# A change to a kernel

A Trainium2 kernel in raw Bass. Each change is traced through the code before it is run; then its result is given, and at the end why.

## The inputs

From the reference program:

~~~python
D_MODEL = 1024
BATCH = 1
SEQ = 256
DEPTH = 2
N_MIXERS = 3
CHUNK = 64
D_FF = 2816
LN_EPS = 1e-5
NORM_EPS = 1e-6
DN_ALPHA = (2 * DEPTH) ** 0.25
DN_BETA = (8 * DEPTH) ** -0.25
GLA_HEADS = 4
GLA_DK = D_MODEL // (2 * GLA_HEADS)
GLA_DV = D_MODEL // GLA_HEADS
GLA_KEY = GLA_HEADS * GLA_DK
GLA_VAL = GLA_HEADS * GLA_DV
GLA_RANK = 16
GLA_TAU = 16.0
GLA_SPLITS = (GLA_KEY, GLA_KEY, GLA_VAL, GLA_VAL, GLA_RANK)
RET_HEADS = 4
RET_DK = D_MODEL // RET_HEADS
RET_DV = 2 * D_MODEL // RET_HEADS
RET_KEY = RET_HEADS * RET_DK
RET_VAL = RET_HEADS * RET_DV
RET_SPLITS = (RET_KEY, RET_KEY, RET_VAL, RET_VAL)
ROPE_BASE = 10000.0
SSD_INNER = 2 * D_MODEL
SSD_HEADDIM = 64
SSD_HEADS = SSD_INNER // SSD_HEADDIM
SSD_GROUPS = 4
SSD_HPG = SSD_HEADS // SSD_GROUPS
SSD_STATE = 128
SSD_CONV = 4
SSD_CONV_DIM = SSD_INNER + 2 * SSD_GROUPS * SSD_STATE
SSD_SPLITS = (SSD_INNER, SSD_CONV_DIM, SSD_HEADS)
N_LAYERS_A = len(range(0, DEPTH, N_MIXERS))
DEPTH_2 = 1
HEAD_DIM = 64
def setup_inputs(seed=0):
    out = dict(first_inputs(seed))
    for name, value in second_inputs(seed + 1).items():
        if name != "x":
            out[name + "_2"] = value
    return out
def setup_inputs(seed=0):
    import zlib
    import numpy as np
    out = dict(_drawn_inputs(seed))
    spreads = {}
    factors = {'gla_b_gate': 5.616,
     'gla_norm_g': 8.0,
     'ret_norm_g': 24.624,
     'b_forget_2': 64.0,
     'ln1_b_2': 2.925,
     'ln2_b_2': 2.869}
    for name, (base, spread) in spreads.items():
        noise = np.random.default_rng([zlib.crc32(name.encode()), seed]).standard_normal(out[name].shape)
        drawn = base * np.exp(spread * noise) if base else spread * noise
        out[name] = __import__('jax').numpy.asarray(drawn.astype(out[name].dtype))
    for name, factor in factors.items():
        out[name] = (out[name] * factor).astype(out[name].dtype)
    return out
~~~

## The kernel

This version passes the check below. Parts that the changes do not touch are left out, as marked.

~~~python
from contextlib import ExitStack
import concourse.bass as bass
import numpy as np
from concourse import mybir
F32 = mybir.dt.float32
F32R = mybir.dt.float32r
U32 = mybir.dt.uint32
ALU = mybir.AluOpType
ACT = mybir.ActivationFunctionType
AX_X = mybir.AxisListType.X
P = 128
D = 1024
TOK = 256
TB = TOK // P
KC = D // P
NCOL = 512
TILE = 2048
POOL_COLS = 1024
RING = 3
# ... lines 20 to 22 left out
GLA_HEADS, GLA_DK, GLA_DV, GLA_RANK, GLA_TAU = 4, 128, 256, 16, 16.0
CHUNK = 64
RET_HEADS, RET_DK, RET_DV = 4, 256, 512
HEADS, HEAD_DIM = 8, 64
IDX_HEADS = 16
# ... lines 28 to 53 left out
def build(nc, io):
    ctx = ExitStack()
    with ctx:
        def sb(name, shape, dt=F32, where=ctx):
            return where.enter_context(nc.sbuf_tensor(name, shape, dt))
        def sem(name):
            return ctx.enter_context(nc.semaphore(name))
# ... lines 61 to 82 left out
        xn = sb("normalised", [P, TB, D])
        resid = sb("residual", [P, TB, D])
        ln_rows = sb("ln_rows", [P, 2, D])
        cst = sb("constants", [P, 4, P])
        ident, tri, later_of, ones = (cst[:, i, :] for i in range(4))
        squares = sb("squares", [P, D])
        bank = ctx.enter_context(nc.psum_tensor("psum", [P, 8, NCOL], F32))
        acc = bank[:, 0:4, :]
# ... lines 91 to 93 left out
        as_pair = lambda t: t.rearrange("p (a b) t -> p a (b t)", a=2)
        two = lambda t: t.rearrange("p (c t) -> p c t", c=2)
        with ExitStack() as ph:
            silu_g = sb("silu_gate", [P, 2, TOK], F32, ph)
            gate_up = sb("gate_up", [P, 4, TOK], F32, ph)
            hid = sb("hidden", [P, 4, TOK], F32, ph)
# ... lines 100 to 124 stand in the diff
        with ExitStack() as ph:
            r_qk = sb("ret_qkT", [P, 2, KC, TOK], F32, ph)
            r_v = sb("ret_v", [P, TB, 2 * D], F32R, ph)
            r_g = sb("ret_g", [P, TB, 2 * D], F32, ph)
# ... lines 129 to 134 left out
            with ExitStack() as over:
                r_cst = sb("ret_constants", [P, 2 * TOK + RET_HEADS * CAUSAL], F32, over)
# ... lines 137 to 141 left out
            r_sum = r_g[:, 0, 0:D].rearrange("p (j b t) -> p j b t", j=2, b=2)
# ... lines 143 to 145 left out
        with ExitStack() as ph:
# ... lines 147 to 149 left out
            with ExitStack() as over:
                a_p = sb("att_p", [P, HEADS, CAUSAL], F32, over)
# ... lines 152 to 175 left out
            sig = [as_pair(a_q[:, 1]), as_pair(a_k[:, 1]), squares[:, :].rearrange("p (t c) -> p t c", t=TB), a_v[:, 0]]
# ... lines 177 to 184 left out
        pair_free = [sem("pair_free0"), sem("pair_free1")]
# ... lines 186 to 195 left out
        var_ready, rstd_ready = sem("var_ready"), sem("rstd_ready")
        xn_ready, resid_ready = sem("xn_ready"), sem("resid_ready")
        rows_loaded = sem("rows_loaded")
        turned, turned_hi, operand_ready = sem("turned"), sem("turned_hi"), sem("operand_ready")
# ... lines 200 to 205 stand in the diff
        gla_loaded, ret_loaded, att_loaded = sem("gla_loaded"), sem("ret_loaded"), sem("att_loaded")
# ... lines 207 to 213 stand in the diff
        rot_ready, rope_done = sem("rot_ready"), sem("rope_done")
        rs_ready, rs_decayed = sem("rs_ready"), sem("rs_decayed")
        rs_hi, rs_split, v_split = sem("rs_hi"), sem("rs_split"), sem("v_split")
        ret_o, ret_normed = sem("ret_o"), sem("ret_normed")
# ... lines 218 to 232 left out
        pairs = [work[:, 0:2, :], work[:, 2:4, :]]
        quarter_pair = [pairs[0], pairs[0], pairs[1], pairs[0]]
        ret_hi = lambda c: r_hi2[:, c:c + 2, :] if c < KC else x_hi[:, c - KC:c - KC + 2, :]
        block_acc = lambda tb: acc[:, 2 * tb:2 * tb + 2, :]
# ... lines 237 to 243 left out
        order = ["ln1", "gla", "ln2", "ln3", "ln4", "ret", "ln5", "ln6", "mrg", "ln7"]
# ... lines 245 to 249 left out
        groups = ((1, range(0, 4)), (1, range(4, 8)), (0, range(8)))
        block_cols = lambda tb: slice(P, CAUSAL) if tb else slice(0, P)
        merge = [("gate", 0, 0), ("gate", 0, 1), ("gate", 0, 2), ("up", 0, 0), ("up", 0, 1),
# ... lines 253 to 259 stand in the diff
        ret_count = lambda u: 6 + u // 2
        pair_count = lambda u: 12 if u == 0 else (13 if u < 8 else 14) + u // 2
        block = ctx.enter_context(nc.Block())
        @block.sync
        def _(sp):
            in_parts = lambda n, parts: io["weights"][n].rearrange("p n -> (p n)").rearrange("(k p n) -> k p n", k=parts, p=P)
            first_tile, second_tile = in_parts(0, 4), in_parts(1, 2)
            def load_chunks(g):
                sp.dma_start(x_turned[:, g * NCOL:(g + 1) * NCOL], io["x_turned"][g]).then_inc(chunks_loaded[g], 16)
            def load_quarter(k):
                sp.dma_start(raw[:, 0, k * NCOL:(k + 1) * NCOL], first_tile[k]).then_inc(quarter_loaded[k] if k < 3 else weight_loaded[0], 16)
# ... lines 271 to 277 left out
            sp.dma_start(raw[:, 1, 0:D], second_tile[0]).then_inc(half_loaded, 16)
            load_chunks(3)
            sp.dma_start(raw[:, 1, D:], second_tile[1]).then_inc(weight_loaded[1], 16)
            sp.dma_start(raw[:, 2, :], io["weights"][2]).then_inc(weight_loaded[2], 16)
            sp.dma_start(ident, io["constants"][:, 0, :]).then_inc(ident_loaded, 16)
            rounds = (N_TILES - RING) // RING
            with sp.Fori(0, rounds) as i:
                for n in range(RING, 2 * RING):
                    src = io["weights"][bass.ds(sp.snap(i * RING + n), 1)].rearrange("a p n -> (a p) n")
                    sp.wait_ge(lo_split, i * RING + (n - RING + 1))
                    sp.dma_start(raw[:, n % RING, :], src).then_inc(weight_loaded[n % RING], 16)
# ... lines 289 to 298 left out
        def _(pool):
            step = [0]
            def link(ins):
                step[0] += 1
                ins.then_inc(pool_step, 1)
# ... lines 304 to 311 left out
            def split_lo_piece(n, ln):
                s = slot_of(n)
                pool.wait_ge(piece_hi, ln)
                nc.gpsimd.tensor_tensor(w_lo[:, s, 0:POOL_COLS], raw[:, s, 0:POOL_COLS], w_hi[:, s, 0:POOL_COLS].bitcast(F32),
                                        ALU.subtract).then_inc(piece_split, 1)
            def load_rows(ln):
                for j in range(2):
                    pool.dma_start(ln_rows[:, j, :], io["ln_rows"][2 * (ln - 1) + j:2 * (ln - 1) + j + 1, :]
                                   .to_broadcast([P, D])).then_inc(rows_loaded, 16)
            def residual(tb, alpha):
                nc.gpsimd.tensor_scalar(resid[:, tb, :], xn[:, tb, :], alpha, 0.0, ALU.mult, ALU.add).then_inc(resid_ready, 1)
# ... lines 323 to 382 left out
        def _(act):
# ... lines 384 to 388 left out
            def split_hi(n, i=0, first_piece=False):
                if n >= N_TILES:
                    return
                s = slot_of(n)
                act.wait_ge(weight_loaded[s], i * 16 + 16 * (n // RING + 1))
                if n >= RING:
                    act.wait_ge(weights_used, i * RING + (n - RING + 1))
                if first_piece:
                    nc.scalar.activation(w_hi[:, s, 0:POOL_COLS], raw[:, s, 0:POOL_COLS], ACT.Copy).then_inc(piece_hi, 1)
                whole = slice(POOL_COLS if first_piece else 0, 2 * D)
                nc.scalar.activation(w_hi[:, s, whole], raw[:, s, whole], ACT.Copy).then_inc(hi_split, 1)
# ... lines 400 to 409 left out
            def layer_norm(ln, end):
                for tb in range(TB):
                    act.wait_ge(mean_ready, 2 * (ln - 1) + tb + 1)
                    for b in range(2):
                        cols = slice(b * NCOL, (b + 1) * NCOL)
                        act.wait_ge(evacuated, 4 * (ln - 1) + 2 * tb + b + 1)
                        link(nc.scalar.activation(squares[:, cols], xn[:, tb, cols], ACT.Square, bias=scaled_mean[:, tb:tb + 1],
                                                  scale=D ** -0.5, accum_out=moment[:, tb, b:b + 1]))
# ... lines 418 to 429 left out
            def ffn(n0, f):
# ... lines 431 to 450 left out
                def summed_step(j, i=0):
# ... lines 452 to 456 left out
                    for at, banks in halves_of(j):
                        nc.scalar.activation(gate_up[:, at:at + 2, :], against_lo(banks), ACT.Copy).then_inc(against_lo_copied, 1)
# ... lines 459 to 469 left out
            def against_lo_half(what, half, n, banks, out, scale=1.0):
                if half:
                    act.wait_ge(weights_used, n + 2)
                else:
                    act.wait_ge(half_ready, half_value(what))
                nc.scalar.activation(out, against_lo(banks), ACT.Copy, scale=scale).then_inc(wide_copied, 1)
            def unit(n, u, out, func=ACT.Copy, scale=1.0):
                split_hi(n + 3)
                act.wait_ge(weights_used, n + 2)
                src = pairs[u % 2]
                ins = nc.scalar.activation(out, src, func, scale=scale)
                ins.then_inc(pair_free[u % 2], 1)
                split_hi(n + 4)
            def quarter_hi_first(n, k):
                cols = slice(k * NCOL, (k + 1) * NCOL)
                act.wait_ge((half_loaded if k < 2 else weight_loaded[1]) if n else quarter_loaded[k] if k < 3 else weight_loaded[0], 16)
                nc.scalar.activation(w_hi[:, n, cols], raw[:, n, cols], ACT.Copy).then_inc(first_hi if k < 3 else hi_split, 1)
            def x_hi_first(g):
                act.wait_ge(chunks_loaded[g], 16)
                nc.scalar.activation(x_hi[:, 2 * g:2 * g + 2, :], x_raw[:, 2 * g:2 * g + 2, :], ACT.Copy).then_inc(x_hi_done, 1)
# ... lines 490 to 501 left out
            act.dma_start(g_gain[:, :], io["gla_gain"]).then_inc(gla_loaded, 16)
# ... lines 503 to 505 left out
            nc.scalar.activation(g_tail_parts[:, :, :], g_tail[:, :, :], ACT.Copy).then_inc(tail_hi_done, 1)
            unit(n, 0, g_v[:, :, 0:512])
            act.wait_ge(low_ready, 1)
            nc.scalar.activation(g_low[:, :], acc[:, 0, 0:TOK], ACT.Copy).then_inc(low_copied, 1)
            flat = lambda t: t.rearrange("p h t -> p (h t)")
            unit(n + 2, 1, g_v[:, :, 512:1024])
# ... lines 512 to 527 stand in the diff
                    last = nc.scalar.activation(x_hi[:, 4 * b + half:4 * b + 4:2, tb * P:(tb + 1) * P],
                                                pairs[b][:, tb, :].rearrange("p (c t) -> p c t", c=4)[:, half::2, :],
                                                ACT.Copy, scale=g_gain[:, half:half + 1])
                last.then_inc(turned_hi, 1)
            def gate_copied(u):
                act.wait_ge(pair_free[u % 2], u // 2 + 1)
                act.sem_inc(unit_copied, 1)
            def square_sums(tb):
                for h in range(GLA_HEADS):
                    act.wait_ge(gla_o, 2 * tb + h // 2 + 1)
                    src = acc[:, 2 * tb + h // 2, (h % 2) * GLA_DV:(h % 2 + 1) * GLA_DV]
                    link(nc.scalar.activation(g_junk[:, :], src, ACT.Square,
# ... lines 540 to 542 left out
            nc.scalar.activation(g_r[:, :, 0:512], pairs[0], ACT.Silu).then_inc(pair_free[0], 1)
# ... lines 544 to 551 left out
            nc.scalar.activation(g_r[:, :, 512:1024], pairs[1], ACT.Silu).then_inc(pair_free[1], 1)
# ... lines 553 to 576 left out
            for u in range(5, 8):
                unit(n, u, r_v[:, :, (u - 4) * 512:(u - 3) * 512])
                n += 2
                if u == 6:
                    act.wait_ge(rs_decayed, RET_HEADS)
                    nc.scalar.activation(s_hi, r_s, ACT.Copy).then_inc(rs_hi, 1)
            def quarter_hi(h):
                for b in range(2):
                    act.wait_ge(turned, turns["ret"] + 2 * h + b + 1)
                    nc.scalar.activation(ret_hi(4 * h + 2 * b), two(quarter_pair[h][:, b, :]), ACT.Copy).then_inc(turned_hi, 1)
            for u in range(8, 12):
# ... lines 588 to 591 left out
                nc.scalar.activation(r_g[:, :, (u - 8) * 512:(u - 7) * 512], pairs[u % 2], ACT.Silu).then_inc(pair_free[u % 2], 1)
                act.wait_ge(pair_free[u % 2], ret_count(u))
# ... lines 594 to 633 left out
            def softmax_exp(br, g):
                tb, heads = groups[g]
                act.wait_ge(max_ready, 3 * br + g + 1)
                for h in heads:
                    ins = nc.scalar.activation(a_p[:, h, block_cols(tb)], a_p[:, h, block_cols(tb)], ACT.Exp,
# ... lines 639 to 647 left out
            def stick_abs(r):
                rows = slice(4 * r, 4 * r + 4)
                act.wait_ge(sb_masked, r + 1)
                link(nc.scalar.activation(a_pt[:, rows, :], a_p[:, rows, :], ACT.Abs))
            def stick_small(r):
                rows = slice(4 * r, 4 * r + 4)
                link(nc.scalar.activation(a_pt[:, rows, :], a_pt[:, rows, :], ACT.Exp, scale=-1.0))
            def stick_ln(r):
                rows = slice(4 * r, 4 * r + 4)
# ... lines 657 to 662 left out
            def stick_exp(r):
                rows = slice(4 * r, 4 * r + 4)
                act.wait_ge(sb_t, r + 1)
                nc.scalar.activation(a_p[:, rows, :], a_p[:, rows, :], ACT.Exp).then_inc(sb_exp, 1)
            def gate(j):
# ... lines 668 to 672 left out
                ins = nc.scalar.activation(sig_of(half, b), pairs[u % 2], ACT.Sigmoid)
# ... lines 674 to 684 left out
            rows = HEAD_DIM + IDX_HEADS + HEADS
# ... lines 686 to 794 left out
        def _(dve):
# ... lines 796 to 802 left out
            def split_lo(n, i=0):
                if n >= N_TILES:
                    return
                s = slot_of(n)
                dve.wait_ge(hi_split, i * RING + (n + 1))
                nc.vector.tensor_tensor(w_lo[:, s, :], raw[:, s, :], w_hi[:, s, :].bitcast(F32),
                                        ALU.subtract).then_inc(lo_split, 1)
            def turn_lo(what, hi, lo, banks, swap=0):
                for b in banks:
                    dve.wait_ge(turned_hi, turns[what] + b + 1)
                    pair = lambda t: t[:, 2 * b:2 * b + 2, :]
# ... lines 814 to 890 left out
            def sum_half(what, half, banks, out, scale=1.0):
                dve.wait_ge(wide_copied, copied_value(what, half))
                return nc.vector.scalar_tensor_tensor(out=out, in0=against_hi(banks), scalar=scale, in1=out, op0=ALU.mult, op1=ALU.add)
            def ffn(n0, f):
                j0 = f * FFN_STEPS
                def hidden(j, up, i=0):
                    dve.wait_ge(silu_done, i * 3 + j + 1)
                    nc.vector.tensor_tensor(hid[:, 0:2, :], silu_g[:, :, :], up, ALU.mult).then_inc(hid_done, 1)
                def hidden_lo(j, slot, src, i=0):
                    dve.wait_ge(hid_hi_done, i * 3 + j + 1)
                    nc.vector.tensor_tensor(hid_lo[:, 2 * slot:2 * slot + 2, :], src,
                                            hid_hi[:, 2 * slot:2 * slot + 2, :].bitcast(F32),
                                            ALU.subtract).then_inc(hid_ready, 1)
# ... lines 904 to 907 left out
                def last_step(j, n):
                    split_lo(n + 2)
                    sum_half(f"ffn{f}", 0, pairs[0], gate_up[:, 0:2, :]).then_inc(last_gate_summed, 1)
# ... lines 911 to 936 left out
            def quarter_lo_first(n, k):
                cols = slice(k * NCOL, (k + 1) * NCOL)
                dve.wait_ge(first_hi if k < 3 else hi_split, 3 * n + k + 1 if k < 3 else n + 1)
                nc.vector.tensor_tensor(w_lo[:, n, cols], raw[:, n, cols], w_hi[:, n, cols].bitcast(F32),
                                        ALU.subtract).then_inc(first_lo if k < 3 else lo_split, 1)
            def x_lo_first(g):
                dve.wait_ge(x_hi_done, g + 1)
                part = lambda t: t[:, 2 * g:2 * g + 2, :]
                nc.vector.tensor_tensor(part(x_lo), part(x_raw), part(x_hi).bitcast(F32), ALU.subtract).then_inc(x_lo_done, 1)
# ... lines 946 to 957 left out
            def tail_lo(lo, whole, hi, count):
                dve.wait_ge(tail_hi_done, count)
                nc.vector.tensor_tensor(lo[:, :, :], whole[:, :, :], hi[:, :, :].bitcast(F32), ALU.subtract).then_inc(tail_ready, 1)
            dve.wait_ge(gla_loaded, 16 * 5)
            dve.wait_ge(tail_hi_done, 1)
# ... lines 963 to 969 stand in the diff
            dve.wait_ge(z_ready, 1)
            for h in range(GLA_HEADS):
                last = nc.vector.tensor_scalar(g_z[:, h, :], acc[:, h, 0:TOK], g_bg[:, h:h + 1], None, ALU.add)
# ... lines 973 to 978 stand in the diff
                                                op0=ALU.min, op1=ALU.subtract))
            for h in range(GLA_HEADS):
                last = nc.vector.tensor_tensor_scan(g_cum[:, h, :], block_keep, g_z[:, h, :], 0.0, ALU.mult, ALU.add)
            link(last)
            cum_b = g_cum[:, :, :].rearrange("p h (b t) -> p (h b) t", t=P)
            nc.vector.tensor_tensor(k_far, g_cum[:, :, P - 1:P].to_broadcast([P, GLA_HEADS, P]), g_cum[:, :, 0:P], ALU.subtract)
# ... lines 985 to 1005 stand in the diff
                head = lambda h: (slice(h * GLA_DV, (h + 1) * GLA_DV), acc[:, 2 * tb + h // 2, (h % 2) * GLA_DV:(h % 2 + 1) * GLA_DV],
# ... lines 1007 to 1018 stand in the diff
                dve.wait_ge(dve_step, step[0])
# ... lines 1020 to 1026 stand in the diff
                    part = lambda t: t[:, 4 * b + half:4 * b + 4:2, tb * P:(tb + 1) * P]
                    last = nc.vector.scalar_tensor_tensor(
                        out=part(x_lo), in0=pairs[b][:, tb, :].rearrange("p (c t) -> p c t", c=4)[:, half::2, :],
                        scalar=g_gain[:, half:half + 1], in1=part(x_hi).bitcast(F32), op0=ALU.mult, op1=ALU.subtract)
# ... lines 1031 to 1049 left out
            def values_lo(u, copied):
                dve.wait_ge(pair_free[u % 2], copied)
                cols = slice(max(u - 4, 0) * NCOL, (max(u - 4, 0) + 1) * NCOL)
                nc.vector.tensor_tensor(v_lo[:, :, cols], pairs[u % 2], r_v[:, :, cols].bitcast(F32), ALU.subtract).then_inc(v_split, 1)
# ... lines 1054 to 1058 left out
            for u in range(4):
                n += 2
                for j in range(2):
                    src = r_sum[:, j]
                    sum_half(f"ret{u + 1}", j, pairs[1 - j], src).then_inc(pair_free[1 - j], 1)
                    dve.wait_ge(pair_free[1 - j], u + 4 + j)
# ... lines 1065 to 1072 left out
            for u in range(5, 8):
# ... lines 1074 to 1077 left out
                if u == 6:
                    dve.wait_ge(rs_hi, 1)
                    nc.vector.tensor_tensor(s_lo, r_s, s_hi.bitcast(F32), ALU.subtract).then_inc(rs_split, 1)
                if u == 5:
                    for h in range(RET_HEADS):
                        dve.wait_ge(rs_ready, h + 1)
                        nc.vector.tensor_tensor(r_s[:, h, :], acc[:, h, 0:CAUSAL], decay[:, h, :],
                                                ALU.mult).then_inc(rs_decayed, 1)
# ... lines 1086 to 1143 left out
            def index_scores(p):
# ... lines 1145 to 1149 left out
                for b in range(2):
                    for i in range(per):
                        h = first + 2 * i + b
                        src = relu[:, p % 2, b * NCOL + i * width:b * NCOL + (i + 1) * width]
# ... lines 1154 to 1164 left out
            def logits(br, g):
# ... lines 1166 to 1174 left out
                for h in heads:
                    b, i = h % 2, (h - heads[0]) // 2
                    src = acc[:, 2 * ((g + br) % 2) + b, i * width:(i + 1) * width]
                    last = nc.vector.tensor_tensor_reduce(
                        out=a_p[:, h, cols], in0=src, in1=a_p[:, h, cols] if br == 0 else causal[:, cols],
                        scale=1.0, scalar=-3.4e38, op0=ALU.add, op1=ALU.max, accum_out=a_max[:, 0, tb, h:h + 1])
# ... lines 1181 to 1206 left out
            def stick_beta(r):
                rows = slice(4 * r, 4 * r + 4)
# ... lines 1209 to 1211 left out
            def stick_logs(r):
                rows = slice(4 * r, 4 * r + 4)
                nc.vector.tensor_tensor(a_p[:, rows, :], a_pt[:, rows, :], a_p[:, rows, :], ALU.subtract).then_inc(sb_l, 1)
            def stick_lo(r):
                dve.wait_ge(sb_hi, r + 1)
                rows = slice(4 * r, 4 * r + 4)
                nc.vector.tensor_tensor(l_lo[:, rows, :], a_p[:, rows, :], l_hi[:, :, :].bitcast(F32), ALU.subtract).then_inc(sb_lo, 1)
            def stick_sum(r):
                dve.wait_ge(sb_later, r + 1)
                rows = slice(4 * r, 4 * r + 4)
# ... lines 1222 to 1392 left out
        def _(pe):
            mm = nc.tensor.matmul
            def three(out, a_hi, a_lo, b_hi, b_lo, start, stop, between=(None, None)):
                if between[0]:
                    between[0]()
                mm(out, a_hi, b_hi, start=start, stop=False, skip_group_check=True)
                if between[1]:
                    between[1]()
                mm(out, a_hi, b_lo, start=False, stop=False, skip_group_check=True)
                return mm(out, a_lo, b_hi, start=False, stop=stop, skip_group_check=True)
# ... lines 1403 to 1412 left out
            def first_unit(n, out, what, turn_second):
                for tb in range(TB):
                    t = slice(tb * P, (tb + 1) * P)
                    for s in range(2):
# ... lines 1417 to 1430 left out
                        def hi_by_lo(last):
                            pe.wait_ge(lo_split, n + s + 1)
                            for c, cols in chunks:
                                ins = mm(out[:, tb, :], x_hi[:, c, t], w_lo[:, slot, cols], start=False,
# ... lines 1435 to 1449 left out
            def tokens_unit(n, out, i=0, between={}):
                for s in range(2):
                    slot = slot_of(n + s)
                    pe.wait_ge(lo_split, i + (n + s + 1))
                    for k in range(4):
                        c = 4 * s + k
                        if c in between:
                            between[c]()
                        cols = slice(k * NCOL, (k + 1) * NCOL)
                        for tb in range(TB):
                            t = slice(tb * P, (tb + 1) * P)
                            last = three(out[:, tb, :], x_hi[:, c, t], x_lo[:, c, t], w_hi[:, slot, cols], w_lo[:, slot, cols],
                                         c == 0, c == KC - 1)
                    last.then_inc(weights_used, 1)
            def features_unit(n, out, i=0, between={}):
# ... lines 1465 to 1491 left out
            def features_halves(n, banks, before, what, plain_second=False, between={}):
                for half in range(2):
                    before[half]()
                    plain = half and plain_second
                    for s in range(2):
                        slot, at = slot_of(n + s), 2 * (2 * half + s)
                        blocks = [(4 * s + k, b, slice(k * NCOL + (2 * half + b) * P, k * NCOL + (2 * half + b + 1) * P))
                                  for k in range(4) for b in range(2)]
                        if at in between:
                            between[at]()
                        if plain:
                            for c, b, cols in blocks:
                                last = three(banks[1][:, 0, b * TOK:(b + 1) * TOK], w_hi[:, slot, cols], w_lo[:, slot, cols],
                                             x_hi[:, c, :], x_lo[:, c, :], c == 0 and b == 0, c == KC - 1)
                        else:
                            if not half:
                                pe.wait_ge(hi_split, n + s + 1)
                            for c, b, cols in blocks:
                                mm(banks[half][:, b, :], w_hi[:, slot, cols], x_both[:, c, :, :].rearrange("p a t -> p (a t)"),
                                   start=c == 0, stop=False, skip_group_check=True)
                            if at + 1 in between:
                                between[at + 1]()
                            if not half:
                                pe.wait_ge(lo_split, n + s + 1)
                            for c, b, cols in blocks:
                                last = mm(banks[half][:, b, 0:TOK], w_lo[:, slot, cols], x_hi[:, c, :],
                                          start=False, stop=c == KC - 1, skip_group_check=True)
                        if half:
                            last.then_inc(weights_used, 1)
                        elif s:
                            last.then_inc(half_ready, 1)
# ... lines 1523 to 1574 left out
            def turn_hidden(j, cols, banks):
                pe.wait_ge(hid_done, j + 1)
                src = hid[:, :, :].rearrange("p c t -> p (c t)")
                for c in range(cols // P):
                    for tb in range(TB):
                        at = (c % 2) * TOK + tb * P
                        ins = nc.tensor.transpose(banks[:, c // 2, at:at + P], src[:, tb * cols + c * P:tb * cols + (c + 1) * P], ident)
# ... lines 1582 to 1584 left out
            def ffn(n0, f):
# ... lines 1586 to 1590 left out
                def step(j, i=0):
# ... lines 1592 to 1602 left out
                    else:
                        features_halves(n0 + 3 * j + 7, pairs, (lambda: pe.wait_ge(gate_summed, summed_before(f, j + 3)),
# ... lines 1605 to 1649 left out
            for c in range(KC):
                for part in (x_hi, x_lo):
                    last = mm(acc[:, 0, 0:TOK], g_tail_parts[:, c, :], part[:, c, :], start=c == 0 and part is x_hi,
                              stop=c == KC - 1 and part is x_lo, skip_group_check=True)
            last.then_inc(low_ready, 1)
            def gate_logits():
                pe.wait_ge(low_copied, 1)
                for h in range(GLA_HEADS):
                    rows = slice(32 * h, 32 * h + 2 * GLA_RANK)
                    last = mm(acc[:, h, 0:TOK], g_wg[rows, :], g_low[rows, :], start=True, stop=True, skip_group_check=True)
                last.then_inc(z_ready, 1)
            def block_scores():
                pe.wait_ge(dec_ready, 1)
                for tb in range(TB):
                    t = slice(tb * P, (tb + 1) * P)
                    for h in range(GLA_HEADS):
                        last = mm(acc[:, 1 + tb, h * P:(h + 1) * P], g_dn[:, h, t], g_up[:, h, t],
                                  start=(h == 0), stop=True, skip_group_check=True)
                    last.then_inc(gs_ready, 1)
                for h in range(GLA_HEADS):
                    last = mm(acc[:, 0, h * P:(h + 1) * P], k_far[:, h, :], q_far[:, h, :],
# ... lines 1671 to 1701 stand in the diff
                         first=True, hooks={(0, 1, 1, 0): lambda: turn_half(1)})
            block_product(N_GLA_OUT + 2, operand_ready, lambda tb, s: turns["gla"] + 2 + tb + 1,
                         [(x_hi, x_lo, c) for c in range(4, 8)], final=2)
            normed_unit(N_FFN1, pairs[0], 2)
# ... lines 1706 to 1710 left out
            def head_scores():
                pe.wait_ge(rope_done, 8)
                for h in range(RET_HEADS):
                    for kb, cols in ((0, slice(0, TOK)), (1, slice(TOK, CAUSAL))):
                        for c in range(2):
                            last = mm(acc[:, h, cols], r_qk[:, 1, 2 * h + c, kb * P:(kb + 1) * P],
# ... lines 1717 to 1731 left out
            def turn_quarter(h):
                pe.wait_ge(mixed, 2 * TB + h + 1)
                for c in range(4):
                    for tb in range(TB):
                        at = (c % 2) * TOK + tb * P
                        ins = nc.tensor.transpose(quarter_pair[h][:, c // 2, at:at + P],
                                                  r_o[:, tb, (4 * h + c) * P:(4 * h + c + 1) * P], ident)
                    if c % 2:
                        ins.then_inc(turned, 1)
            def first_quarter():
                pe.wait_ge(pair_free[0], ret_count(10))
                turn_quarter(0)
            between = {8: {4: lambda: head_outputs(0)}, 11: {4: first_quarter}}
            for u in range(1, RET_UNITS):
                if u < 5:
                    features_halves(n + 2 * u, (pairs[1], pairs[0]), (lambda: u > 1 and pe.wait_ge(pair_free[1], u + 2),
                                                                      lambda: (pe.wait_ge(pair_free[0], u + 3),
                                                                               u == 1 and pe.wait_ge(v_split, 1))), f"ret{u}")
                    continue
                pe.wait_ge(pair_free[u % 2], ret_count(u) - 1)
# ... lines 1752 to 1781 left out
            def unit(u, kind, **between):
                await_pair(u)
                kind(n + 2 * u, pairs[u % 2], **between)
# ... lines 1785 to 1790 left out
            def turn_small():
                pe.wait_ge(small_copied, 1)
                rows = slice(HEAD_DIM, HEAD_DIM + IDX_HEADS + HEADS)
# ... lines 1794 to 1796 left out
            def dots(p):
# ... lines 1798 to 1803 left out
                for i in range(NCOL // width):
                    for b in range(2):
                        h = first + 2 * i + b
                        rows = slice(HEAD_DIM * b, HEAD_DIM * (b + 1))
# ... lines 1808 to 1821 left out
            def key_sums(g):
                tb, heads = groups[g]
                width = TOK if tb else P
                for i in range(len(heads) // 2):
                    for part in range(2):
                        for b in range(2):
                            rows = slice(HEAD_DIM * b, HEAD_DIM * b + HEADS)
# ... lines 1829 to 1832 left out
            def logits(br, g):
                tb, heads = groups[g]
                width = TOK if tb else P
                for h in heads:
                    b, i = h % 2, (h - heads[0]) // 2
                    rows = slice(HEAD_DIM * b, HEAD_DIM * (b + 1))
# ... lines 1839 to 1850 left out
            def values(br, pt):
                for h in range(HEADS):
                    rows = slice(HEAD_DIM * (h % 2), HEAD_DIM * (h % 2 + 1))
# ... lines 1854 to 1857 left out
                    last = mm(out[:, P:TOK], a_v[:, br, 1, cols], pt[:, h, TOK:CAUSAL], start=False, stop=True,
                              skip_group_check=True)
# ... lines 1860 to 1864 left out
            def stick_logits(r):
                for i in range(4):
                    h = 4 * r + i
                    rows = slice(HEAD_DIM * (h % 2), HEAD_DIM * (h % 2 + 1))
# ... lines 1869 to 1903 left out
            def turn_merged(half):
                pe.wait_ge(merged_ready, half + 1)
                for c in range(4 * half, 4 * half + 4):
                    for tb in range(TB):
                        at = (c % 2) * TOK + tb * P
                        ins = nc.tensor.transpose(work[:, (c // 2 + 2) % 4, at:at + P], merged[:, tb, c * P:(c + 1) * P], ident)
# ... lines 1910 to 2046 left out
    gla = np.concatenate([keep] + [i[:, None] <= i[None, :]] * GLA_HEADS, 1).astype(f)
# ... lines 2048 to 2057 left out
    before = np.where(np.concatenate([i[:, None] < t[None, :], i[:, None] < i[None, :]], 1), 0.0, NEG)
    att = np.stack([np.where(gap >= 0, 0.0, NEG), -gap, before], 1).astype(f)
    return square, gla, ret, att
def kernel(**inputs):
# ... lines 2062 to 2065 left out
    square, gla, ret, att = _constants()
# ... lines 2067 to 2087 left out
    io, data = {}, {}
    for name, v in arrays.items():
        data[f"in_{name}"] = np.ascontiguousarray(v)
        io[name] = nc.dram_tensor(f"in_{name}", v.shape, F32, kind="ExternalInput").ap()
    io["out"] = nc.dram_tensor("out_0", (TB, P, D), F32, kind="ExternalOutput").ap()
# ... lines 2093 to 2095 left out
~~~

## The check

Each version is built for the chip and then run in the instruction-level simulator with its race detector on. The run must end, and the outputs must be finite and agree with the reference within bounds. A version can fail by a data race, a semaphore race, a deadlock, NaN or inf, wrong values, a read of memory that it has not written, or a refusal by the build. The simulator fills memory that was never written with NaN and refuses most reads of bytes that still belong to an earlier tile.

## Change 1, to the kernel above

~~~diff
--- before.py
+++ after.py
@@ -100,25 +100,30 @@
             hid_hi = sb("hidden_hi", [P, 12, TOK], F32R, ph)
             hid_lo = sb("hidden_lo", [P, 12, TOK], F32R, ph)
         with ExitStack() as ph:
-            g_qT = sb("gla_qT", [P, GLA_HEADS, TOK], F32, ph)
-            g_kT = sb("gla_kT", [P, GLA_HEADS, TOK], F32, ph)
-            g_v = sb("gla_v", [P, TB, D], F32, ph)
+            g_qk = sb("gla_qkT", [P, 2, GLA_HEADS, TOK], F32, ph)
+            g_qT, g_kT = g_qk[:, 0], g_qk[:, 1]
+            g_o = g_qk[:, :, :, :].rearrange("p a h t -> p a (h t)")
+            g_v = sb("gla_v", [P, TB, D], F32R, ph)
             g_r = sb("gla_r", [P, TB, D], F32, ph)
-            g_z = sb("gla_z", [P, GLA_HEADS, TOK], F32, ph)
-            g_t = sb("gla_t", [P, GLA_HEADS, TOK], F32, ph)
             g_cum = sb("gla_cum", [P, GLA_HEADS, TOK], F32, ph)
             g_up = sb("gla_exp_mid", [P, GLA_HEADS, TOK], F32, ph)
             g_dn = sb("gla_exp_minus_mid", [P, GLA_HEADS, TOK], F32, ph)
             g_far = sb("gla_across", [P, GLA_HEADS, TOK], F32, ph)
             g_mid = sb("gla_from_middle", [P, GLA_HEADS, TOK], F32, ph)
-            g_s = sb("gla_scores", [P, TB + 1, GLA_HEADS, P], F32, ph)
+            g_s = sb("gla_scores", [P, TB, GLA_HEADS, P], F32, ph)
             g_tail = sb("gla_w_low", [P, KC, P], F32, ph)
             g_tail_parts = sb("gla_w_low_parts", [P, KC, P], F32R, ph)
             g_low = sb("gla_low", [P, TOK], F32, ph)
             g_wg = sb("gla_w_gate", [P, GLA_DK], F32, ph)
-            g_gain = sb("gla_gain", [P, 2], F32, ph)
             g_cst = sb("gla_constants", [P, TOK + GLA_HEADS * P], F32, ph)
             g_junk = sb("gla_junk", [P, GLA_DV], F32, ph)
+            g_v_lo = sb("gla_v_lo", [P, TB, D], F32R, ph)
+            g_s_lo = sb("gla_scores_lo", [P, TB + 1, GLA_HEADS * P], F32R, ph)
+            with ExitStack() as over:
+                g_z = sb("gla_z", [P, GLA_HEADS, TOK], F32, over)
+                g_t = sb("gla_t", [P, GLA_HEADS, TOK], F32, over)
+            g_s_hi = sb("gla_scores_hi", [P, TB + 1, GLA_HEADS * P], F32R, ph)
+            g_gain = sb("gla_gain", [P, 2], F32, ph)
             block_keep = g_cst[:, 0:TOK]
             causal_mask = g_cst[:, TOK:TOK + GLA_HEADS * P]
             k_far, q_far = g_far[:, :, 0:P], g_far[:, :, P:TOK]
@@ -200,6 +205,7 @@
         silu_done, hid_done = sem("silu_done"), sem("hid_done")
         against_lo_copied, gate_summed, up_summed = sem("against_lo_copied"), sem("gate_summed"), sem("up_summed")
         hid_turned, hid_hi_done, hid_ready = sem("hid_turned"), sem("hid_hi_done"), sem("hid_ready")
+        gla_half, gv_split, gs_hi, gs_split = sem("gla_half"), sem("gv_split"), sem("gs_hi"), sem("gs_split")
         half_ready, wide_copied, last_gate_summed = sem("half_ready"), sem("wide_copied"), sem("last_gate_summed")
         dve_step, pool_step, act_step = sem("dve_step"), sem("pool_step"), sem("act_step")
         out_stored = sem("out_stored")
@@ -207,7 +213,6 @@
         low_ready, low_copied, z_ready = sem("low_ready"), sem("low_copied"), sem("z_ready")
         naz_ready, ln1p_ready, cum_ready = sem("naz_ready"), sem("ln1p_ready"), sem("cum_ready")
         exp_ready, dec_ready = sem("exp_ready"), sem("dec_ready")
-        far_copied = sem("far_copied")
         gs_ready, gs_masked = sem("gs_ready"), sem("gs_masked")
         gla_o = sem("gla_o")
         ss_ready, gate_ready, mixed = sem("ss_ready"), sem("gate_ready"), sem("mixed")
@@ -253,7 +258,7 @@
                  ("gate", 1, 0), ("gate", 1, 1), ("gate", 1, 2), ("up", 1, 0), ("up", 1, 1), ("up", 0, 2), ("up", 1, 2)]
         merge_tile = [N_MERGE + sum(2 if m[0] == "gate" else 1 for m in merge[:j]) for j in range(len(merge))]
         sig_of = lambda half, b: sig[3 if (half, b) == (1, 2) else b]
-        wide = ["ffn0", "ffn1", "ffn2", "ret1", "ret2", "ret3", "ret4", "ffn3", "sec1", "sec2", "sec8", "sec9"]
+        wide = ["ffn0", "gla2", "gla3", "ffn1", "ffn2", "ret1", "ret2", "ret3", "ret4", "ffn3", "sec1", "sec2", "sec8", "sec9"]
         half_value = lambda what: wide.index(what) + 1
         copies_of = lambda what: 1 if what.startswith("ffn") else 2
         copied_value = lambda what, half: sum(copies_of(w) for w in wide[:wide.index(what)]) + half + 1
@@ -512,16 +517,23 @@
             act.wait_ge(naz_ready, 1)
             link(nc.scalar.activation(g_t[:, :, :], g_t[:, :, :], ACT.Exp))
             nc.scalar.activation(g_t[:, :, :], g_t[:, :, :], ACT.Ln, bias=1.0).then_inc(ln1p_ready, 1)
-            unit(n + 4, 2, as_pair(g_qT[:, :, :]), scale=GLA_DK ** -0.5)
+            for half in range(2):
+                against_lo_half("gla2", half, n + 4, pairs[half], g_qT[:, 2 * half:2 * half + 2, :], GLA_DK ** -0.5)
+                split_hi(n + 7 + half)
             act.wait_ge(cum_ready, 1)
             nc.scalar.activation(k_far, k_far, ACT.Exp, scale=1.0 / GLA_TAU)
             nc.scalar.activation(q_far, g_cum[:, :, P:TOK], ACT.Exp, scale=1.0 / GLA_TAU)
             nc.scalar.activation(g_up[:, :, :], g_mid[:, :, :], ACT.Exp, scale=1.0 / GLA_TAU)
             nc.scalar.activation(g_dn[:, :, :], g_mid[:, :, :], ACT.Exp, scale=-1.0 / GLA_TAU).then_inc(exp_ready, 1)
-            unit(n + 6, 3, as_pair(g_kT[:, :, :]))
+            for half in range(2):
+                against_lo_half("gla3", half, n + 6, block_acc(half), g_kT[:, 2 * half:2 * half + 2, :])
+                split_hi(n + 9 + half)
             split_hi(n + 11)
+            for tb in range(TB):
+                act.wait_ge(gs_masked, tb + 1)
+                nc.scalar.activation(g_s_hi[:, tb, :], g_s[:, tb].rearrange("p h i -> p (h i)"), ACT.Copy).then_inc(gs_hi, 1)
             act.wait_ge(gs_ready, TB + 1)
-            nc.scalar.activation(g_s[:, TB].rearrange("p h i -> p (h i)"), acc[:, 0, :], ACT.Copy).then_inc(far_copied, 1)
+            nc.scalar.activation(g_s_hi[:, TB, :], acc[:, 0, :], ACT.Copy).then_inc(gs_hi, 1)
             def gained_hi(tb, b):
                 act.wait_ge(turned, turns["gla"] + 2 * b + tb + 1)
                 for half in range(2):
@@ -963,7 +975,14 @@
             second = lambda t: t.rearrange("p c (h s r) -> p (c h) s r", s=2, r=GLA_RANK)[:, :, 1, :]
             nc.vector.tensor_tensor(second(g_tail_parts[:, :, :]), second(g_tail[:, :, :]), second(g_tail_parts[:, :, :]).bitcast(F32),
                                     ALU.subtract).then_inc(tail_ready, 1)
+            def gla_values_lo(u):
+                dve.wait_ge(pair_free[u], 1)
+                cols = slice(u * NCOL, (u + 1) * NCOL)
+                nc.vector.tensor_tensor(g_v_lo[:, :, cols], pairs[u], g_v[:, :, cols].bitcast(F32), ALU.subtract).then_inc(gv_split, 1)
+            def gla_sum(u, half, banks, t, scale, done):
+                sum_half(f"gla{u}", half, banks, t[:, 2 * half:2 * half + 2, :], scale).then_inc(done, 1)
             split_lo(n + 3)
+            gla_values_lo(0)
             split_lo(n + 4)
             link(nc.vector.memset(g_s[:, 0:TB, :, :], 0.0))
             split_lo(n + 5)
@@ -973,6 +992,7 @@
             link(last)
             nc.vector.scalar_tensor_tensor(out=g_t[:, :, :], in0=g_z[:, :, :], scalar=-1.0, in1=g_z[:, :, :],
                                            op0=ALU.mult, op1=ALU.min).then_inc(naz_ready, 1)
+            gla_values_lo(1)
             split_lo(n + 6)
             dve.wait_ge(ln1p_ready, 1)
             link(nc.vector.scalar_tensor_tensor(out=g_z[:, :, :], in0=g_z[:, :, :], scalar=0.0, in1=g_t[:, :, :],
@@ -985,21 +1005,30 @@
             nc.vector.tensor_tensor(g_mid[:, :, :].rearrange("p h (b t) -> p (h b) t", t=P), cum_b,
                                     cum_b[:, :, CHUNK - 1:CHUNK].to_broadcast([P, TB * GLA_HEADS, P]),
                                     ALU.subtract).then_inc(cum_ready, 1)
-            for j in range(7, 10):
-                split_lo(n + j)
+            split_lo(n + 7)
+            for half in range(2):
+                gla_sum(2, half, pairs[half], g_qT, GLA_DK ** -0.5, pair_free[half])
+            split_lo(n + 8)
+            for half in range(2):
+                gla_sum(3, half, block_acc(half), g_kT, 1.0, gla_half)
             dve.wait_ge(exp_ready, 1)
-            for pair in pair_free:
+            for pair in (*pair_free, gla_half):
                 dve.wait_ge(pair, 2)
             nc.vector.tensor_tensor(k_far, g_kT[:, :, 0:P], k_far, ALU.mult)
             nc.vector.tensor_tensor(q_far, g_qT[:, :, P:TOK], q_far, ALU.mult)
             nc.vector.tensor_tensor(g_up[:, :, :], g_qT[:, :, :], g_up[:, :, :], ALU.mult)
             nc.vector.tensor_tensor(g_dn[:, :, :], g_kT[:, :, :], g_dn[:, :, :], ALU.mult).then_inc(dec_ready, 1)
-            split_lo(n + 10)
-            split_lo(n + 11)
+            split_lo(n + 9)
             for tb in range(TB):
                 dve.wait_ge(gs_ready, tb + 1)
                 nc.vector.copy_predicated(g_s[:, tb].rearrange("p h i -> p (h i)"), causal_mask.bitcast(U32),
                                           acc[:, 1 + tb, :]).then_inc(gs_masked, 1)
+            for j in range(TB + 1):
+                dve.wait_ge(gs_hi, j + 1)
+                whole = g_s[:, j].rearrange("p h i -> p (h i)") if j < TB else acc[:, 0, :]
+                nc.vector.tensor_tensor(g_s_lo[:, j, :], whole, g_s_hi[:, j, :].bitcast(F32), ALU.subtract).then_inc(gs_split, 1)
+            split_lo(n + 10)
+            split_lo(n + 11)
             def gated_output(tb):
                 count[0] += 1
                 dve.wait_ge(rstd_ready, count[0])
@@ -1007,12 +1036,12 @@
                                   rstd[:, 4 * tb + h:4 * tb + h + 1])
                 for h in range(2, 4):
                     cols, src, root = head(h)
-                    last = nc.vector.tensor_scalar(g_v[:, tb, cols], src, root, None, ALU.mult)
+                    last = nc.vector.tensor_scalar(g_o[:, tb, cols], src, root, None, ALU.mult)
                 mark(last)
                 dve.wait_ge(unit_copied, 1)
                 for h in range(2):
                     cols, src, root = head(h)
-                    last = nc.vector.scalar_tensor_tensor(out=g_v[:, tb, cols], in0=src, scalar=root, in1=g_r[:, tb, cols],
+                    last = nc.vector.scalar_tensor_tensor(out=g_o[:, tb, cols], in0=src, scalar=root, in1=g_r[:, tb, cols],
                                                           op0=ALU.mult, op1=ALU.mult)
                 last.then_inc(mixed, 1)
             def gated_rest():
@@ -1020,7 +1049,7 @@
                 dve.wait_ge(unit_copied, 2)
                 for tb in range(TB):
                     cols = slice(2 * GLA_DV, 4 * GLA_DV)
-                    nc.vector.tensor_tensor(g_v[:, tb, cols], g_v[:, tb, cols], g_r[:, tb, cols], ALU.mult).then_inc(mixed, 1)
+                    nc.vector.tensor_tensor(g_o[:, tb, cols], g_o[:, tb, cols], g_r[:, tb, cols], ALU.mult).then_inc(mixed, 1)
             def gained_lo(tb, b):
                 dve.wait_ge(turned_hi, turns["gla"] + 2 * b + tb + 1)
                 for half in range(2):
@@ -1671,31 +1700,35 @@
                               start=(h == 0), stop=True, skip_group_check=True)
                 last.then_inc(gs_ready, 1)
             def block_outputs():
-                pe.wait_ge(gs_masked, TB)
-                pe.wait_ge(far_copied, 1)
+                pe.wait_ge(gs_split, TB + 1)
                 for tb in range(TB):
                     for h in range(GLA_HEADS):
                         out = acc[:, 2 * tb + h // 2, (h % 2) * GLA_DV:(h % 2 + 1) * GLA_DV]
-                        cols = slice(h * GLA_DV, (h + 1) * GLA_DV)
-                        last = mm(out, g_s[:, tb, h, :], g_v[:, tb, cols], start=(h % 2 == 0), stop=tb == 0, skip_group_check=True)
+                        cols, rows = slice(h * GLA_DV, (h + 1) * GLA_DV), slice(h * P, (h + 1) * P)
+                        last = three(out, g_s_hi[:, tb, rows], g_s_lo[:, tb, rows], g_v[:, tb, cols], g_v_lo[:, tb, cols],
+                                     h % 2 == 0, tb == 0)
                         if tb:
-                            last = mm(out, g_s[:, TB, h, :], g_v[:, 0, cols], start=False, stop=True, skip_group_check=True)
+                            last = three(out, g_s_hi[:, TB, rows], g_s_lo[:, TB, rows], g_v[:, 0, cols], g_v_lo[:, 0, cols], False, True)
                         if h % 2:
                             last.then_inc(gla_o, 1)
             def turn_gated(tb, half):
                 pe.wait_ge(mixed, 2 * half + tb + 1)
                 for j in range(4):
                     c = 4 * half + j
-                    ins = nc.tensor.transpose(pairs[half][:, tb, j * P:(j + 1) * P], g_v[:, tb, c * P:(c + 1) * P], ident)
+                    ins = nc.tensor.transpose(pairs[half][:, tb, j * P:(j + 1) * P], g_o[:, tb, c * P:(c + 1) * P], ident)
                 ins.then_inc(turned, 1)
             def turn_half(half):
                 pe.wait_ge(pair_free[half], 3)
                 for tb in range(TB):
                     turn_gated(tb, half)
             tokens_unit(n + 2, pairs[1], between={4: gate_logits})
-            for u, between in ((2, {}), (3, {}), (4, {4: block_scores})):
-                pe.wait_ge(pair_free[u % 2], u // 2)
-                (features_unit if u < 4 else tokens_unit)(n + 2 * u, pairs[u % 2], between=between)
+            def await_values(u):
+                pe.wait_ge(pair_free[u], 1)
+                pe.wait_ge(gv_split, u + 1)
+            features_halves(n + 4, pairs, (lambda: await_values(0), lambda: await_values(1)), "gla2")
+            features_halves(n + 6, (block_acc(0), block_acc(1)), (lambda: pe.wait_ge(naz_ready, 1), lambda: None), "gla3")
+            pe.wait_ge(pair_free[0], 2)
+            tokens_unit(n + 8, pairs[0], between={4: block_scores})
             pe.wait_ge(pair_free[1], 2)
             tokens_unit(n + 10, pairs[1], between={0: block_outputs, 6: lambda: turn_half(0)})
             block_product(N_GLA_OUT, operand_ready, lambda tb, s: turns["gla"] + tb + 1, [(x_hi, x_lo, c) for c in range(4)],
~~~

### Trace

1. The hunks, in order.
- Allocation: g_qT and g_kT become halves of g_qk, with g_o a view over both. g_v becomes F32R and g_s loses its third block. g_v_lo, g_s_lo and g_s_hi are new. g_z and g_t go into a nested stack `over`, and g_s_hi and g_gain are allocated after it.
- Semaphores: gla_half, gv_split, gs_hi and gs_split are added; far_copied is removed.
- `wide` gains "gla2" and "gla3".
- ACT: units 2 and 3 become half copies, and the scores are rounded to g_s_hi.
- DVE: value lows, half sums and score lows are added; some split_lo calls move; gated output goes to g_o.
- PE: two features_halves calls (pairs, then the acc banks), and block_outputs by `three`.

2. Does g_qk stay intact while needed? ACT writes q and k through against_lo_half, and DVE completes them in gla_sum. Their last reads are the four DVE products ending in dec_ready. g_o[:, 0] covers the q bytes and g_o[:, 1] the k bytes. It is first written in gated_output, which reads block outputs that PE makes only after dec_ready and gs_split. All four heads' columns are written (h 2,3, then 0,1) before turn_gated waits `mixed`. Closed.

3. Counts through `wide`. ffn0 has half_value 1 and one copy. gla2 is 2 with copies 2 and 3; gla3 is 3 with copies 4 and 5. Half 0 of each increments half_ready once, and each against_lo_half increments wide_copied once. Later names are looked up in the same list, so they shift together. The counts agree.

4. Shapes of the halves. features_halves writes banks[half][:, b, :] as 512 columns (hi|lo of x), for feature block 2*half+b. That is heads 2*half and 2*half+1, the slice of g_qT that is passed. The scale is on both the copy and the sum. The bodies of against_lo/against_hi are left out.

5. PSUM reuse. Half 0 of gla2 overwrites pairs[0]. ACT's read is covered by pair_free[0]>=1 and DVE's value low by gv_split>=1; pairs[1] likewise by 1 and 2. DVE reads pairs[u] only after ACT's increment, so the two engines do not share a bank at once. gla3 overwrites acc banks 0-3: the z adds precede naz_ready on DVE, and PE waits for it. The ACT read of acc[:, 0] was covered by low_copied. Next, block_scores waits dec_ready, which follows both gla_sum(3) calls. block_outputs waits gs_split 3, after DVE's copy_predicated reads of banks 1 and 2 and the last reads of bank 0. DVE reads bank 0 only at gs_hi 3, after ACT's copy. No collision appears.

6. Could the ring of three deadlock?
- ACT: unit(n+2,1) ends with split_hi(n+6). gla2 half 0, then split_hi(n+7) needs weights_used n+5, given by PE's half 1, s=0. That half needs gv_split 2, which DVE gives after naz_ready without needing n+7.
- split_hi(n+8) needs n+6, the end of gla2. DVE meanwhile passes split_lo(n+6), cum_ready and split_lo(n+7), so gla3 half 0 has lo_split n+8.
- split_hi(n+9) and (n+10) need n+7 and n+8, from gla3 half 1.
- split_hi(n+11) needs n+9, from tokens_unit(n+8) s=0. That wants lo_split n+9, i.e. split_lo(n+8), placed before the gla3 sums, and pair_free[0]>=2 from gla_sum(2,0).
- s=1 wants split_lo(n+9), placed after dec_ready and before the masks; block_scores then runs. split_lo(n+10) and (n+11) come after the score lows, when ACT has issued both hi splits. No cycle.

7. The `three` calls. Both operands are F32R, each written as F32R by ACT or DVE. For h=0, start=True clears the bank. For h=1, the first product finds clear bits in columns 256-511 and overwrites; the next two add. For tb=1 the far term runs with start False and adds. The PSUM page's first_mm rule gives the right sums. DVE's low of block 2 has one PSUM and one SBUF input, which is legal.

8. Bytes of the overlay. Let `over` begin at B. g_z is 4*256*4 = 4096 B: B to B+4096. g_t is B+4096 to B+8192. The stack closes, so its space is given back. g_s_hi is 3*512*4 = 6144 B: B to B+6144. g_gain, 8 B, begins at B+6144, assuming the next free byte; rounding up to any usual alignment leaves it below B+8192. So g_gain lies inside g_t, at offset 2048, which is g_t[:, 2, 0:2].

9. Is g_s_hi safe there? Its first write waits gs_masked, long after cum_ready. DVE's last reads of g_z (the scan) and g_t precede cum_ready. Yes, safe.

10. Is g_gain safe there? Its writer is `act.dma_start(g_gain[:, :], io["gla_gain"]).then_inc(gla_loaded, 16)`, issued before unit(n, 0). DVE waits `gla_loaded, 16 * 5` ahead of the tail work. Afterwards DVE writes the whole of g_t (min(-z, z), then naz_ready), and ACT rewrites it with Exp and then Ln bias=1.0. No printed line reloads g_gain. The readers come later: gained_hi uses `scale=g_gain[:, half:half + 1]` and gained_lo `scalar=g_gain[:, half:half + 1]`. Both therefore read ln(1+exp(-|z|)) of head 2, tokens 0 and 1, instead of the norm gain.

11. What form does this take? The DMA is ordered before g_t's writes by gla_loaded, provided its five loads include g_gain (the other load lines are partly left out). Reads follow g_t's writes on ACT behind cum_ready and, for DVE, behind ln1p_ready. Thus no unordered pair is evident. The bytes are written and finite, between 0 and 0.693. The addresses are inside both tensors, and raw allocation has no owner check on such a read in the printed code. hi and lo use the same false gain, so they agree on a wrong product. The gain multiplies every feature of the GLA output on each partition, so the error enters the whole layer and is far above rounding size.

12. Space: g_v_lo adds 8 KiB and g_s_lo 6 KiB, g_s gives back 2 KiB, and g_s_hi fits in the overlay. The growth is 12 KiB in a phase of about 84 KiB. The retention phase holds 48 KiB in three tensors plus hidden ones, so the full total cannot be formed.

13. Weighing: synchronisation, tile order and PSUM use hold. The certain fault, on every schedule, is g_gain loaded early into bytes that g_t then overwrites. The forecast is a run that ends with finite but wrong outputs. A race report is the lesser possibility, should the DMA not be covered by the five counted loads; a space refusal is smaller still.

Verdict before the run: it gives wrong values (chance of passing: 5 in 100).

### Result

The version read memory that it had not written, or went out of bounds.

~~~text
RuntimeError: Attempt to read data for sbuf tensor gla_gain (id: 57) accessed memory that's potentially conflicting with
  - gla_t (line 58, 
~~~

## Trying a fix

Step 10 found this fault: the refused read is of `gla_gain`, and the conflicting tensor is `gla_t`; the message is cut after "line 58". The gain needs bytes outside the overlay, so its allocation returns to its old place before `g_cst`. `g_s_hi` is written late enough to stay.

~~~diff
--- before.py
+++ after.py
@@ -116,4 +116,5 @@
             g_low = sb("gla_low", [P, TOK], F32, ph)
             g_wg = sb("gla_w_gate", [P, GLA_DK], F32, ph)
+            g_gain = sb("gla_gain", [P, 2], F32, ph)
             g_cst = sb("gla_constants", [P, TOK + GLA_HEADS * P], F32, ph)
             g_junk = sb("gla_junk", [P, GLA_DV], F32, ph)
@@ -124,5 +125,4 @@
                 g_t = sb("gla_t", [P, GLA_HEADS, TOK], F32, over)
             g_s_hi = sb("gla_scores_hi", [P, TB + 1, GLA_HEADS * P], F32R, ph)
-            g_gain = sb("gla_gain", [P, 2], F32, ph)
             block_keep = g_cst[:, 0:TOK]
             causal_mask = g_cst[:, TOK:TOK + GLA_HEADS * P]
~~~

With `g_gain` allocated before `over` opens, neither `g_z`, `g_t` nor `g_s_hi` shares its bytes, and the early load survives to both readers. The peak of the phase grows by 8 bytes plus any padding, and no semaphore count moves. The remaining risk is a second fault behind the refusal, such as an order between `g_s_hi` and the overlay's earlier accesses. Steps 5, 6 and 9 speak against one, so a pass is likely. Chance of passing: 90 in 100.

The patched version passed the check.

The run confirms that moving `g_gain` back between `g_wg` and `g_cst` clears the refusal, with outputs within bounds and no race reported; the patched version was not run on a chip. The patch cures the fault, adds no order, and keeps every other part of the change, `g_s_hi` in the overlay included. It gives up only the gain's place inside the reclaimed bytes.

## Why change 1 failed

The stated check decides the case: it refuses most reads of bytes that still belong to an earlier tile, this one among them. The load under the gain's own name does not help, because `g_t` is written on the same bytes after that load and before the first use of the gain. The message does not print the reading instruction. Of the two printed readers `gained_hi` comes first, because `gained_lo` waits for `turned_hi`, which `gained_hi` raises.

Before the change `g_z`, `g_t` and `g_gain` were all allocated in `ph`, each with its own bytes, so an early load was harmless. `g_s_hi` may overlay both tensors because it is written after their last use and before its own reads.

A chip would be harmed too: by the code, the gain read would be a softplus intermediate, giving wrong values (not run).

The trace in hindsight. Step 10 found the cause. Step 11 turned it into the wrong outcome: "raw allocation has no owner check on such a read in the printed code". The check's own text says the simulator "refuses most reads of bytes that still belong to an earlier tile", and this read is one of them, so the run stops before any output can be compared. Step 13 inherited the error and did not list this outcome even among the lesser ones. The pass of the patched version agrees with its finding that synchronisation and PSUM use hold.

Step 12's growth holds. `g_v_lo` is 8192 bytes, `g_s_lo` 6144 and the loss from `g_s` 2048, which is 12288 net. `g_z` and `g_t` leave the flat list, but the overlay region peaks at the same 8192 bytes, so 12 KiB stands. The printed tensors of the phase add up to 85504 bytes, or 83.5 KiB, which agrees with "about 84 KiB".

To carry over. When a buffer is allocated after a closed nested stack, add up its offset to see which earlier buffers share its bytes. Then compare the last write to the new buffer before each of its reads with the writes of the earlier buffers to the shared bytes. If one of those comes between that write and the read, this simulator refuses most such reads under the new name, and then stops before values are compared.
